# A change to a kernel

A Trainium2 kernel in Tile. Each change is traced through the code before it is run; then its result is given, and at the end why.

## The inputs

From the reference program:

~~~python
D_MODEL = 1024
BATCH = 1
SEQ = 512
DEPTH = 2
N_A = DEPTH // 2
N_B = DEPTH - N_A
GLA_HEADS = 4
GLA_QK = D_MODEL // 2
GLA_V = D_MODEL
GLA_HEAD_K = GLA_QK // GLA_HEADS
GLA_HEAD_V = GLA_V // GLA_HEADS
GATE_RANK = 16
GATE_TAU = 16.0
GLA_CHUNK = 64
GLA_IN = 2 * GLA_QK + 2 * GLA_V + GATE_RANK
SB_HEADS = 16
SB_HEAD_DIM = D_MODEL // SB_HEADS
BLOCK_Q = 128
D_FF = 4 * D_MODEL
DEEPNORM_ALPHA = (2.0 * DEPTH) ** 0.25
DEEPNORM_BETA = (8.0 * DEPTH) ** -0.25
LN_EPS = 1e-5
RMS_EPS = 1e-6
kernel_name = "yoco_gla_stickbreaking_deepnorm"
_drawn_inputs = setup_inputs
def setup_inputs(seed: int = 0) -> dict:
    key = jax.random.key(seed)
    ks = jax.random.split(key, 16)
    nrm = lambda k, shape, s: jax.random.normal(k, shape, jnp.float32) * s
    return {
        "x": nrm(ks[0], (BATCH, SEQ, D_MODEL), 1.0),
        "gla_w_in": nrm(ks[1], (N_A, D_MODEL, GLA_IN), D_MODEL ** -0.5),
        "gla_w_a2": nrm(ks[2], (N_A, GATE_RANK, GLA_QK), GATE_RANK ** -0.5),
        "gla_b_a": nrm(ks[3], (N_A, GLA_QK), 0.1),
        "gla_norm_g": 1.0 + nrm(ks[4], (N_A, GLA_HEAD_V), 0.02),
        "gla_w_o": nrm(ks[5], (N_A, GLA_V, D_MODEL), GLA_V ** -0.5 * DEEPNORM_BETA),
        "kv_w": nrm(ks[6], (D_MODEL, 2 * D_MODEL), D_MODEL ** -0.5),
        "sb_w_q": nrm(ks[7], (N_B, D_MODEL, D_MODEL), D_MODEL ** -0.5),
        "sb_w_o": nrm(ks[8], (N_B, D_MODEL, D_MODEL), D_MODEL ** -0.5 * DEEPNORM_BETA),
        "mlp_w_up": nrm(ks[9], (DEPTH, D_MODEL, D_FF), D_MODEL ** -0.5),
        "mlp_w_down": nrm(ks[10], (DEPTH, D_FF, D_MODEL), D_FF ** -0.5 * DEEPNORM_BETA),
        "ln_g": 1.0 + nrm(ks[11], (DEPTH, 2, D_MODEL), 0.02),
        "ln_b": nrm(ks[12], (DEPTH, 2, D_MODEL), 0.02),
    }
def setup_inputs(seed=0):
    import zlib
    import numpy as np
    out = dict(_drawn_inputs(seed))
    spreads = {}
    factors = {'gla_b_a': 6.289, 'gla_norm_g': 8.0}
    for name, (base, spread) in spreads.items():
        noise = np.random.default_rng([zlib.crc32(name.encode()), seed]).standard_normal(out[name].shape)
        drawn = base * np.exp(spread * noise) if base else spread * noise
        out[name] = __import__('jax').numpy.asarray(drawn.astype(out[name].dtype))
    for name, factor in factors.items():
        out[name] = (out[name] * factor).astype(out[name].dtype)
    return out
~~~

## The kernel

This version passes the check below.

~~~python
import math
from contextlib import ExitStack
import concourse.bass as bass
import concourse.tile as tile
from concourse import mybir
from concourse._compat import with_exitstack
F32 = mybir.dt.float32
F32R = mybir.dt.float32r
I32 = mybir.dt.int32
AF = mybir.ActivationFunctionType
ALU = mybir.AluOpType
P = 128
S = 512
D = 1024
NT = S // P
NK = D // P
DFF = 4096
QK = 512
HV = 256
GH = 4
RANK = 16
CH = 64
SBH = 16
DH = 64
ALPHA = 4.0 ** 0.25
LN_EPS = 1e-5
RMS_EPS = 1e-6
ECAP = 2.0 ** 60
@with_exitstack
def yoco_kernel(ctx: ExitStack, tc: tile.TileContext, x, gla_w_in, gla_w_a2, gla_b_a, gla_norm_g,
                gla_w_o, kv_w, sb_w_q, sb_w_o, mlp_w_up, mlp_w_down, ln_g, ln_b, out):
    nc = tc.nc
    x2 = x[0]
    out2 = out[0]
    w_in = gla_w_in[0]
    const = ctx.enter_context(tc.tile_pool(name="const", bufs=1))
    big = ctx.enter_context(tc.tile_pool(name="big", bufs=1))
    wts = ctx.enter_context(tc.tile_pool(name="wts", bufs=1))
    psp = ctx.enter_context(tc.tile_pool(name="psp", bufs=8, space=bass.MemoryType.PSUM))
    uid = [0]
    def nm(s):
        uid[0] += 1
        return f"{s}{uid[0]}"
    def bank():
        return psp.tile([P, 512], F32, tag="b", name=nm("ps"))
    def row_tile():
        return big.tile([P, D], F32, tag="h", bufs=4, name=nm("h"))
    def unit(dtype):
        return big.tile([P, 4, 512], dtype, tag="T", bufs=8, name=nm("T"))
    def split_piece(src, a):
        raw = wts.tile([P, 1024], F32, tag="raw", bufs=3, name=nm("raw"))
        nc.sync.dma_start(out=raw.rearrange("p (a b) -> p a b", a=a), in_=src)
        hi = wts.tile([P, 1024], F32R, tag="hi", bufs=6, name=nm("hi"))
        nc.scalar.activation(hi, raw, AF.Copy)
        lo = wts.tile([P, 1024], F32R, tag="lo", bufs=6, name=nm("lo"))
        nc.vector.tensor_tensor(lo, raw, hi.bitcast(F32), op=ALU.subtract)
        v = lambda w: w.rearrange("p (a b) -> p a b", a=a)
        return v(hi), v(lo)
    def pieces_512(w, r0, nkt, c0):
        got = []
        for kp in range(nkt // 2):
            hi, lo = split_piece(
                w[r0 + 256 * kp:r0 + 256 * kp + 256, c0:c0 + 512].rearrange("(a p) c -> p a c", p=P), 2)
            got += [(hi[:, 0, :], lo[:, 0, :]), (hi[:, 1, :], lo[:, 1, :])]
        return got
    def piece_128(w, c0):
        hi, lo = split_piece(w[:, c0:c0 + 128].rearrange("(a p) c -> p a c", p=P), 8)
        return [(hi[:, k, :], lo[:, k, :]) for k in range(8)]
    def mm3(ps, a, b, first, last):
        nc.tensor.matmul(ps, lhsT=a[0], rhs=b[0], start=first, stop=False)
        nc.tensor.matmul(ps, lhsT=a[0], rhs=b[1], start=False, stop=False)
        nc.tensor.matmul(ps, lhsT=a[1], rhs=b[0], start=False, stop=last)
    def put(hi, lo, ps):
        nc.scalar.activation(hi, ps, AF.Copy)
        nc.vector.tensor_tensor(lo, ps, hi.bitcast(F32), op=ALU.subtract)
    class Split:
        def __init__(self, n=2):
            self.hi, self.lo = [], []
            for _ in range(n):
                self.grow()
        def grow(self):
            self.hi.append(unit(F32R))
            self.lo.append(unit(F32R))
        def k(self, kt, c0=0, cn=512):
            u, i = divmod(kt, 4)
            return self.hi[u][:, i, c0:c0 + cn], self.lo[u][:, i, c0:c0 + cn]
    def transpose_into(sp, u, t, src):
        ps = bank()
        for i in range(4):
            nc.tensor.transpose(out=ps[:, 128 * i:128 * i + 128], in_=src[:, 128 * i:128 * i + 128], identity=ident)
        c = slice(128 * t, 128 * t + 128)
        put(sp.hi[u][:, :, c], sp.lo[u][:, :, c], ps.rearrange("p (a b) -> p a b", a=4))
    nc.scalar.preload_act_table_set("natural_log_exp_and_others")
    def tri(pool, name, dtype, val, fill, pattern, op, mult, base=0):
        t = pool.tile([P, P], dtype, name=name)
        nc.gpsimd.memset(t, val)
        nc.gpsimd.affine_select(out=t, in_=t, pattern=pattern, compare_op=op, fill=fill, base=base,
                                channel_multiplier=mult)
        return t
    ident = tri(const, "ident", F32, 0.0, 1.0, [[-1, P]], ALU.not_equal, 1)
    mhalf = const.tile([P, GH * NT], F32, name="mhalf")
    nc.gpsimd.memset(mhalf, -0.5)
    def lnvec(l, i):
        g = const.tile([P, D], F32, tag="lng", name=nm("lng"))
        b = const.tile([P, D], F32, tag="lnb", name=nm("lnb"))
        nc.sync.dma_start(out=g, in_=ln_g[l, i].partition_broadcast(P))
        nc.sync.dma_start(out=b, in_=ln_b[l, i].partition_broadcast(P))
        return g, b
    def small(n, tag):
        return const.tile([P, n], F32, tag=tag, bufs=3, name=nm(tag))
    def add_residual(ht, n, ps, first):
        c = slice(512 * n, 512 * n + 512)
        if first:
            nc.vector.scalar_tensor_tensor(ht[:, c], ht[:, c], ALPHA, ps, op0=ALU.mult, op1=ALU.add)
        else:
            nc.vector.tensor_tensor(ht[:, c], ps, ht[:, c], op=ALU.add)
    def layer_norm(ht, vec):
        g, b = vec
        st = const.tile([P, 2, 6], F32, tag="bst", bufs=3, name=nm("bst"))
        for n in range(2):
            nc.vector.bn_stats(out=st[:, n, :], in_=ht[:, 512 * n:512 * n + 512])
        mv = small(2, "mv")
        nc.vector.bn_aggr(out=mv, in_=st)
        ve = small(1, "ve")
        nc.vector.tensor_scalar(ve, mv[:, 1:2], LN_EPS, None, op0=ALU.add)
        rs = small(1, "rs")
        nc.gpsimd.tensor_tensor(rs, ve, mhalf[:, 0:1], op=ALU.pow)
        for n in range(2):
            c = slice(512 * n, 512 * n + 512)
            nc.vector.scalar_tensor_tensor(ht[:, c], ht[:, c], mv[:, 0:1], g[:, c], op0=ALU.subtract, op1=ALU.mult)
        for n in range(2):
            c = slice(512 * n, 512 * n + 512)
            nc.vector.scalar_tensor_tensor(ht[:, c], ht[:, c], rs, b[:, c], op0=ALU.mult, op1=ALU.add)
    def finish(mm, vec, hs, sp):
        def turn(t):
            for u in range(2):
                transpose_into(sp, u, t, hs[t][:, 512 * u:512 * u + 512])
        for t in range(NT):
            mm(t)
            layer_norm(hs[t], vec)
            if t in (1, 2):
                turn(t - 1)
        return [lambda: turn(2), lambda: turn(3)]
    def rows(sp, t, pcs, ks):
        ps = bank()
        for i, k in enumerate(ks):
            mm3(ps, sp.k(k, 128 * t, 128), pcs[i], i == 0, i == len(ks) - 1)
        return ps
    def cols(sp, pcs):
        ps = bank()
        for k in range(8):
            mm3(ps, pcs[k], sp.k(k), k == 0, k == 7)
        return ps
    K8 = range(8)
    gl = tc.tile_pool(name="gla", bufs=1, reuse_waits="tile")
    glp = gl.__enter__()
    amask = tri(glp, "amask", I32, 1, 0.0, [[1, P]], ALU.is_ge, -1)
    onerow = glp.tile([CH, 1], F32, name="onerow")
    nc.gpsimd.memset(onerow, 0.0)
    nc.gpsimd.affine_select(out=onerow, in_=onerow, pattern=[[0, 1]], compare_op=ALU.not_equal, fill=1.0,
                            base=-RANK, channel_multiplier=1)
    def g2():
        return glp.tile([P, 512], F32, tag="g2", bufs=14, name=nm("g"))
    xs = [row_tile() for _ in range(NT)]
    for t in range(NT):
        for n in range(2):
            nc.sync.dma_start(out=xs[t][:, 512 * n:512 * n + 512],
                              in_=x2[128 * t:128 * t + 128, 512 * n:512 * n + 512])
    xT = Split()
    for t in range(NT):
        for u in range(2):
            transpose_into(xT, u, t, xs[t][:, 512 * u:512 * u + 512])
    v0, v1 = unit(F32), unit(F32)
    gmask = glp.tile([P, S], F32, name="gmask")
    nc.gpsimd.memset(gmask, 1.0)
    nc.gpsimd.memset(gmask.rearrange("p (c i) -> p c i", i=CH)[:, :, 0:1], 0.0)
    wa_raw = glp.tile([P, 8, RANK], F32, name="wa_raw")
    nc.sync.dma_start(out=wa_raw, in_=w_in[:, 2 * QK + 2 * D:].rearrange("(a p) c -> p a c", p=P))
    wa = glp.tile([P, 8, P], F32R, name="wa")
    nc.gpsimd.memset(wa.bitcast(F32), 0.0)
    nc.scalar.activation(wa[:, :, 0:RANK], wa_raw, AF.Copy)
    nc.vector.tensor_tensor(wa[:, :, 32:32 + RANK], wa_raw, wa[:, :, 0:RANK].bitcast(F32), op=ALU.subtract)
    a2 = glp.tile([CH, QK], F32, name="a2")
    nc.gpsimd.memset(a2, 0.0)
    nc.sync.dma_start(out=a2[:RANK, :], in_=gla_w_a2[0])
    nc.sync.dma_start(out=a2[RANK:RANK + 1, :], in_=gla_b_a[0:1, :])
    nc.sync.dma_start(out=a2[32:32 + RANK, :], in_=gla_w_a2[0])
    normg = glp.tile([P, HV], F32, name="normg")
    nc.sync.dma_start(out=normg, in_=gla_norm_g[0].partition_broadcast(P))
    pcs = pieces_512(w_in, 0, 8, 2 * QK)
    for t in range(NT):
        ps = rows(xT, t, pcs, K8)
        nc.scalar.activation(v0[:, t, :], ps, AF.Copy)
    ps = bank()
    for k in range(8):
        xh, xl = xT.k(k)
        nc.tensor.matmul(ps, lhsT=wa[:, k, :], rhs=xh, start=(k == 0), stop=False)
        nc.tensor.matmul(ps, lhsT=wa[:, k, :], rhs=xl, start=False, stop=(k == 7))
    a1 = glp.tile([CH, S], F32, name="a1")
    nc.scalar.activation(a1, ps[:CH, :], AF.Identity, bias=onerow)
    pcs = pieces_512(w_in, 0, 8, 2 * QK + 512)
    cs = unit(F32)
    for h in range(GH):
        ps = rows(xT, h, pcs, K8)
        nc.scalar.activation(v1[:, h, :], ps, AF.Copy)
        ps = bank()
        nc.tensor.matmul(ps, lhsT=a2[:, 128 * h:128 * h + 128], rhs=a1, start=True, stop=True)
        e = g2()
        nc.scalar.activation(e, ps, AF.Exp, scale=-1.0)
        nc.vector.tensor_scalar(e, e, ECAP, None, op0=ALU.min)
        nc.scalar.activation(e, e, AF.Ln, bias=1.0)
        nc.vector.scalar_tensor_tensor(e, ps, -1.0, e, op0=ALU.mult, op1=ALU.max)
        nc.vector.tensor_tensor_scan(cs[:, h, :], gmask, e, 0.0, op0=ALU.mult, op1=ALU.add)
    os_ = [row_tile() for _ in range(NT)]
    ss = glp.tile([P, GH, NT], F32, name="ss")
    rstd = glp.tile([P, GH, NT], F32, name="rstd")
    c4 = lambda a: a.rearrange("p (t c i) -> p t c i", c=2, i=CH)
    class Head:
        def __init__(self, h):
            self.h = h
        def decays(self):
            h = self.h
            b = cs[:, h, :]
            b3 = b.rearrange("p (c i) -> p c i", i=CH)
            last = b3[:, :, CH - 1:CH]
            self.e1, self.e2, self.e3 = g2(), g2(), g2()
            nc.vector.tensor_tensor(self.e3.rearrange("p (c i) -> p c i", i=CH), b3,
                                    last.broadcast_to([P, 8, CH]), op=ALU.subtract)
            nc.scalar.activation(self.e2, b, AF.Exp, scale=1.0 / 16.0)
            nc.scalar.activation(self.e3, self.e3, AF.Exp, scale=1.0 / 16.0)
            nc.scalar.activation(self.e1, b, AF.Exp, scale=-1.0 / 16.0)
            dec = glp.tile([P, NT, 2], F32, tag="dec", bufs=2, name=nm("dec"))
            nc.scalar.activation(dec.rearrange("p a (b o) -> p (a b) o", o=1), last, AF.Exp, scale=-1.0 / 16.0)
            self.dec2 = glp.tile([P, NT, 1], F32, tag="dec2", bufs=2, name=nm("dec2"))
            nc.vector.tensor_tensor(self.dec2, dec[:, :, 0:1], dec[:, :, 1:2], op=ALU.mult)
            self.fq = glp.tile([P, NT, 2, 1], F32, tag="fq", bufs=2, name=nm("fq"))
            self.fk = glp.tile([P, NT, 2, 1], F32, tag="fk", bufs=2, name=nm("fk"))
            nc.gpsimd.memset(self.fq, 1.0)
            nc.gpsimd.memset(self.fk, 1.0)
            nc.gpsimd.tensor_copy(out=self.fq[:, :, 1, :], in_=dec[:, :, 0:1])
            nc.gpsimd.tensor_copy(out=self.fk[:, :, 0, :], in_=dec[:, :, 1:2])
        def keys(self):
            ps = cols(xT, piece_128(w_in, QK + 128 * self.h))
            self.kd, self.ke, self.k2 = self.e2, self.e3, g2()
            nc.vector.tensor_tensor(self.ke, ps, self.e3, op=ALU.mult)
            nc.vector.tensor_tensor(self.kd, ps, self.e2, op=ALU.mult)
            nc.vector.tensor_tensor(c4(self.k2), c4(self.ke), self.fk.broadcast_to([P, NT, 2, CH]), op=ALU.mult)
        def queries(self):
            ps = cols(xT, piece_128(w_in, 128 * self.h))
            self.qd, self.q2 = self.e1, g2()
            nc.vector.scalar_tensor_tensor(self.qd, ps, 128.0 ** -0.5, self.e1, op0=ALU.mult, op1=ALU.mult)
            nc.vector.tensor_tensor(c4(self.q2), c4(self.qd), self.fq.broadcast_to([P, NT, 2, CH]), op=ALU.mult)
        def scores(self):
            kd, qd, ke = self.kd, self.qd, self.ke
            kps = bank()
            for t in range(NT - 1):
                c = slice(128 * t, 128 * t + 128)
                nc.tensor.transpose(out=kps[:, c], in_=self.k2[:, c], identity=ident)
            self.kr = g2()
            nc.scalar.activation(self.kr[:, :384], kps[:, :384], AF.Copy)
            aps = bank()
            for t in range(NT):
                c = slice(128 * t, 128 * t + 128)
                nc.tensor.matmul(aps[:, c], lhsT=kd[:, c], rhs=qd[:, c], start=True, stop=True)
                nc.tensor.matmul(aps[0:CH, 128 * t + CH:128 * t + 128], lhsT=ke[:, 128 * t:128 * t + CH],
                                 rhs=qd[:, 128 * t + CH:128 * t + 128], start=True, stop=True)
            self.att = g2()
            nc.gpsimd.memset(self.att, 0.0)
            nc.vector.copy_predicated(self.att.rearrange("p (t c) -> p t c", t=NT),
                                      amask.unsqueeze(1).broadcast_to([P, NT, P]),
                                      aps.rearrange("p (t c) -> p t c", t=NT))
        def outputs(self):
            h = self.h
            vh, vc = (v0, v1)[h // 2], 256 * (h % 2)
            v = lambda t: vh[:, t, vc:vc + HV]
            sts = [None]
            for t in range(NT - 1):
                ups = bank()[:, :HV]
                nc.tensor.matmul(ups, lhsT=self.kr[:, 128 * t:128 * t + 128], rhs=v(t), start=True, stop=True)
                st = glp.tile([P, HV], F32, tag="state", bufs=4, name=nm("state"))
                if t == 0:
                    nc.vector.tensor_copy(out=st, in_=ups)
                else:
                    nc.vector.scalar_tensor_tensor(st, sts[t], self.dec2[:, t, :], ups, op0=ALU.mult, op1=ALU.add)
                sts.append(st)
            for t in range(NT):
                c = slice(128 * t, 128 * t + 128)
                ops = bank()[:, :HV]
                nc.tensor.matmul(ops, lhsT=self.att[:, c], rhs=v(t), start=True, stop=(t == 0))
                if t > 0:
                    nc.tensor.matmul(ops, lhsT=self.q2[:, c], rhs=sts[t], start=False, stop=True)
                junk = glp.tile([P, HV], F32, tag="junk", bufs=2, name=nm("junk"))
                nc.scalar.activation(junk, ops, AF.Square, accum_out=ss[:, h, t:t + 1])
                nc.vector.tensor_tensor(os_[t][:, HV * h:HV * h + HV], ops, normg, op=ALU.mult)
            nc.vector.tensor_scalar(ss[:, h, :], ss[:, h, :], 1.0 / HV, RMS_EPS, op0=ALU.mult, op1=ALU.add)
            nc.gpsimd.tensor_tensor(rstd[:, h, :], ss[:, h, :], mhalf[:, :NT], op=ALU.pow)
    heads = [Head(h) for h in range(GH)]
    heads[0].decays()
    heads[0].keys()
    heads[0].queries()
    for h in range(1, GH):
        heads[h].decays()
        heads[h].keys()
        heads[h - 1].scores()
        heads[h].queries()
        heads[h - 1].outputs()
    onT = Split(0)
    def gate(t, n, pcs):
        ps = rows(xT, t, pcs, K8)
        sg = g2()
        nc.scalar.activation(sg, ps, AF.Silu)
        for j in range(2):
            h = 2 * n + j
            c = slice(HV * h, HV * h + HV)
            nc.vector.scalar_tensor_tensor(os_[t][:, c], os_[t][:, c], rstd[:, h, t:t + 1],
                                           sg[:, HV * j:HV * j + HV], op0=ALU.mult, op1=ALU.mult)
    def turn_gated(t, n):
        transpose_into(onT, n, t, os_[t][:, 512 * n:512 * n + 512])
    pcs = pieces_512(w_in, 0, 8, 2 * QK + D)
    heads[3].scores()
    onT.grow()
    gate(0, 0, pcs)
    heads[3].outputs()
    for t in (1, 2, 3):
        gate(t, 0, pcs)
        turn_gated(t - 1, 0)
    pcs = pieces_512(w_in, 0, 8, 2 * QK + D + 512)
    onT.grow()
    gate(0, 1, pcs)
    turn_gated(3, 0)
    for t in (1, 2, 3):
        gate(t, 1, pcs)
        turn_gated(t - 1, 1)
    tc.keep_in_program_order(nc.scalar.preload_act_table_set("sigmoid_and_others"))
    hs = [row_tile() for _ in range(NT)]
    for t in range(NT):
        nc.sync.dma_start(out=hs[t], in_=x2[128 * t:128 * t + 128, :])
    vec = lnvec(0, 0)
    pcs = pieces_512(gla_w_o[0], 0, 8, 0)
    for t in range(NT):
        add_residual(hs[t], 0, rows(onT, t, pcs, K8), True)
        if t == 0:
            turn_gated(3, 1)
    hT = Split()
    pcs = pieces_512(gla_w_o[0], 0, 8, 512)
    late = finish(lambda t: add_residual(hs[t], 1, rows(onT, t, pcs, K8), True), vec, hs, hT)
    gl.__exit__(None, None, None)
    NG = DFF // 512
    def mlp(l, hT, late, done):
        ml = tc.tile_pool(name=nm("mlp"), bufs=1, reuse_waits="tile")
        mlp_ = ml.__enter__()
        def work():
            return mlp_.tile([P, 512], F32, tag="w2", bufs=6, name=nm("w"))
        def up(g):
            pcs = pieces_512(mlp_w_up[l], 0, 8, 512 * g)
            pss = [bank() for _ in range(4)]
            for c0, cn in ((0, 256), (256, 256)) if g == 0 else ((0, 512),):
                for k in range(8):
                    if g == 0 and c0 == 0 and k == 6:
                        for f in late:
                            f()
                    for f in range(4):
                        mm3(pss[f][:, c0:c0 + cn], tuple(w[:, 128 * f:128 * f + 128] for w in pcs[k]),
                            hT.k(k, c0, cn), k == 0, k == 7)
            sq = Split(1)
            for f in range(4):
                r, s2 = work(), work()
                nc.scalar.activation(r, pss[f], AF.Relu)
                nc.vector.tensor_tensor(s2, pss[f], r, op=ALU.mult)
                put(sq.hi[0][:, f, :], sq.lo[0][:, f, :], s2)
            return sq
        def down(g, sq):
            pcs = [pieces_512(mlp_w_down[l], 512 * g, 4, 512 * n) for n in range(2)]
            def mm(t, n):
                add_residual(hs[t], n, rows(sq, t, pcs[n], range(4)), g == 0)
            if g < NG - 1:
                for n in range(2):
                    for t in range(NT):
                        mm(t, n)
                return None
            def both(t):
                mm(t, 0)
                mm(t, 1)
            return done(both)
        sqs = [up(0)]
        for g in range(NG):
            if g + 1 < NG:
                sqs.append(up(g + 1))
            got = down(g, sqs[g])
        ml.__exit__(None, None, None)
        return got
    vec = lnvec(0, 1)
    h2T = Split(0)
    def done0(mm):
        h2T.grow()
        h2T.grow()
        return finish(mm, vec, hs, h2T)
    late = mlp(0, hT, late, done0)
    sbx = tc.tile_pool(name="sb", bufs=1, reuse_waits="tile")
    sbp = sbx.__enter__()
    low = sbp.tile([P, 5 * P], F32, name="low")
    nc.gpsimd.memset(low, 0.0)
    for c0 in (0, P):
        nc.gpsimd.affine_select(out=low[:, c0:c0 + P], in_=low[:, c0:c0 + P], pattern=[[1, P]],
                                compare_op=ALU.is_gt, fill=-1.0e30, base=-(P - 1), channel_multiplier=1)
    lows = (low[:, P:5 * P], low[:, 0:4 * P], low[:, P:3 * P])
    begin = sbp.tile([P, 6 * P], F32, name="begin")
    nc.gpsimd.memset(begin, 0.0)
    nc.gpsimd.memset(begin[:, 256:257], 1.0)
    begins = (begin[:, 256:768], begin[:, 128:640], begin[:, 0:512])
    vs = [unit(F32), unit(F32)]
    for n in range(2):
        pcs = pieces_512(kv_w, 0, 8, D + 512 * n)
        for t in range(NT):
            nc.scalar.activation(vs[n][:, t, :], rows(h2T, t, pcs, K8), AF.Copy)
            if n == 0 and t < 2:
                late[t]()
    A0, A1 = slice(0, DH), slice(DH, P)
    HALVES = ((A0, A1), (A1, A0))
    class Pair:
        def __init__(self, p):
            self.p = p
        def keys(self):
            ps = cols(h2T, piece_128(kv_w, P * self.p))
            self.kh = sbp.tile([P, 2, S], F32R, tag="kh", bufs=2, name=nm("kh"))
            self.kl = sbp.tile([P, S], F32R, tag="kl", bufs=2, name=nm("kl"))
            for a, (own, other) in enumerate(HALVES):
                nc.scalar.activation(self.kh[own, a, :], ps[own, :], AF.Copy)
                nc.vector.tensor_tensor(self.kl[own, :], ps[own, :], self.kh[own, a, :].bitcast(F32), op=ALU.subtract)
                nc.scalar.activation(self.kh[other, a, :], ps[own, :], AF.Copy)
        def queries(self):
            ps = cols(h2T, piece_128(sb_w_q[0], P * self.p))
            self.qs = sbp.tile([P, 2, S], F32R, tag="qs", bufs=2, name=nm("qs"))
            for a, (own, other) in enumerate(HALVES):
                nc.scalar.activation(self.qs[own, a, :], ps[own, :], AF.Copy, scale=DH ** -0.5)
                nc.vector.scalar_tensor_tensor(self.qs[other, a, :], ps[own, :], DH ** -0.5,
                                               self.qs[own, a, :].bitcast(F32), op0=ALU.mult, op1=ALU.subtract)
        def weights(self):
            self.ws = []
            for kind, segs in ((0, ((0, 3, 0),)), (1, ((0, 2, 0), (0, 0, 384))), (0, ((1, 3, 0),)),
                               (1, ((1, 2, 0), (1, 0, 384))), (2, ((0, 1, 0), (1, 1, 256)))):
                zs = {a: bank() for a in {a for a, _, _ in segs}}
                for a, i, f in segs:
                    own = HALVES[a][0]
                    n = P * (i + 1)
                    q = self.qs[:, a, P * i:P * i + P]
                    z = zs[a][:, f:f + n]
                    nc.tensor.matmul(z, lhsT=q, rhs=self.kh[:, a, 0:n], start=True, stop=False)
                    nc.tensor.matmul(z, lhsT=q[own], rhs=self.kl[own, 0:n], start=False, stop=True)
                r = sbp.tile([P, S + 1], F32, tag="r", bufs=3, name=nm("r"))
                sg = sbp.tile([P, S], F32, tag="sg", bufs=2, name=nm("sg"))
                w = sbp.tile([P, S], F32, tag="w", bufs=5, name=nm("w"))
                nc.gpsimd.memset(r[:, 0:1], 1.0)
                rb = r[:, 1:S + 1]
                if len(zs) == 1:
                    nc.vector.tensor_tensor(rb, zs[segs[0][0]][:, ::-1], lows[kind], op=ALU.add)
                else:
                    for a, i, f in segs:
                        n = P * (i + 1)
                        nc.vector.tensor_tensor(rb[:, S - f - n:S - f], zs[a][:, f:f + n][:, ::-1], lows[kind], op=ALU.add)
                nc.scalar.activation(sg, rb, AF.Sigmoid)
                nc.scalar.activation(rb, rb, AF.Sigmoid, scale=-1.0)
                nc.vector.tensor_tensor_scan(rb, rb, begins[kind], 1.0, op0=ALU.mult, op1=ALU.max)
                nc.vector.tensor_tensor(w, sg[:, ::-1], r[:, 0:S][:, ::-1], op=ALU.mult)
                self.ws.append((segs, w))
        def turn(self):
            self.wt = [sbp.tile([P, 13 * P], F32, tag="wt", bufs=2, name=nm("wt")) for _ in range(2)]
            for segs, w in self.ws:
                ps = bank()
                for b in range(4):
                    nc.tensor.transpose(out=ps[:, P * b:P * b + P], in_=w[:, P * b:P * b + P], identity=ident)
                for a, i, f in segs:
                    wt = self.wt[a]
                    base = wt[:, P * i:P * i + P]
                    to = bass.AP(base.tensor, base.offset, [list(base.ap[0]), [3 * P, i + 1], [1, P]])
                    nc.scalar.activation(to, ps[:, f:f + P * (i + 1)].rearrange("p (a b) -> p a b", b=P), AF.Copy)
        def outputs(self, hi, lo):
            ops = bank()
            for j in range(NT):
                n = P * (NT - j)
                for a in range(2):
                    hd = 2 * self.p + a
                    nc.tensor.matmul(ops[HALVES[a][0], P * j:512],
                                     lhsT=vs[hd // 8][:, j, DH * (hd % 8):DH * (hd % 8) + DH],
                                     rhs=self.wt[a][:, 512 * j:512 * j + n], start=(j == 0), stop=(j == NT - 1),
                                     skip_group_check=True)
            put(hi, lo, ops)
    NP = SBH // 2
    pairs = [Pair(p) for p in range(NP)]
    oA = Split(1)
    parts = [(oA.hi[0][:, i, :], oA.lo[0][:, i, :]) for i in range(4)]
    vec = lnvec(1, 0)
    pairs[0].keys()
    pairs[0].queries()
    pairs[0].weights()
    for p in range(NP):
        if p + 1 < NP:
            pairs[p + 1].keys()
            pairs[p + 1].queries()
        else:
            for n in range(2):
                pcs = pieces_512(sb_w_o[0], 0, 4, 512 * n)
                for t in range(NT):
                    add_residual(hs[t], n, rows(oA, t, pcs, range(4)), True)
        pairs[p].turn()
        if p + 1 < NP:
            pairs[p + 1].weights()
        if p in (4, 6):
            u = unit(F32R)
            parts += [(u[:, i, :], u[:, 2 + i, :]) for i in range(2)]
        pairs[p].outputs(*parts[p])
    pcs = [pieces_512(sb_w_o[0], 512, 4, 512 * n) for n in range(2)]
    h3T = Split()
    def part2(t):
        c = slice(P * t, P * t + P)
        pss = [bank(), bank()]
        for k in range(4):
            for n in range(2):
                mm3(pss[n], tuple(o[:, c] for o in parts[4 + k]), pcs[n][k], k == 0, k == 3)
        for n in range(2):
            add_residual(hs[t], n, pss[n], False)
    late = finish(part2, vec, hs, h3T)
    sbx.__exit__(None, None, None)
    vec2 = lnvec(1, 1)
    def done1(mm):
        for t in range(NT):
            mm(t)
            layer_norm(hs[t], vec2)
            for n in range(2):
                nc.sync.dma_start(out=out2[128 * t:128 * t + 128, 512 * n:512 * n + 512],
                                  in_=hs[t][:, 512 * n:512 * n + 512])
    mlp(1, h3T, late, done1)
_INS = ['x', 'gla_w_in', 'gla_w_a2', 'gla_b_a', 'gla_norm_g', 'gla_w_o', 'kv_w', 'sb_w_q', 'sb_w_o',
        'mlp_w_up', 'mlp_w_down', 'ln_g', 'ln_b']
_OUTS = [((1, 512, 1024), 'float32')]
def kernel(**inputs):
    import numpy as _np
    import concourse.bacc as _bacc
    import concourse.tile as _tile
    from concourse import mybir as _mybir
    from concourse.bass_utils import run_bass_kernel_spmd as _run
    nc = _bacc.Bacc("TRN2", target_bir_lowering=False, num_devices=1)
    arrays, args = {}, []
    for name in _INS:
        a = _np.ascontiguousarray(inputs[name])
        arrays[f"in_{name}_dram"] = a
        args.append(nc.dram_tensor(f"in_{name}_dram", a.shape, _mybir.dt.from_np(a.dtype), kind="ExternalInput").ap())
    for i, (shape, dtype) in enumerate(_OUTS):
        dt = _mybir.dt.from_np(_np.dtype(dtype))
        args.append(nc.dram_tensor(f"out_{i}_dram", shape, dt, kind="ExternalOutput").ap())
    with _tile.TileContext(nc) as tc:
        yoco_kernel(tc, *args)
    r = _run(nc, [arrays], core_ids=[0])
    got = tuple(r.results[0][f"out_{i}_dram"] for i in range(len(_OUTS)))
    return got[0]
~~~

## The check

Each version is built for the chip and then run in the instruction-level simulator with its race detector on. The run must end, and the outputs must be finite and agree with the reference within bounds. A version can fail by a data race, a semaphore race, a deadlock, NaN or inf, wrong values, a read of memory that it has not written, or a refusal by the build. The simulator fills memory that was never written with NaN and refuses most reads of bytes that still belong to an earlier tile. Tile gives a tile its slot at its first write; tiles of one tag take their slots in the order in which the code first writes them, while other ready work may be reordered; a deadlock over slots is found when the kernel is built.

## Change 1, to the kernel above

~~~diff
--- before.py
+++ after.py
@@ -47,20 +47,22 @@
         return big.tile([P, D], F32, tag="h", bufs=4, name=nm("h"))
     def unit(dtype):
         return big.tile([P, 4, 512], dtype, tag="T", bufs=8, name=nm("T"))
-    def split_piece(src, a):
+    low_eng = [nc.vector]
+    def split_piece(src, a, pin=False):
         raw = wts.tile([P, 1024], F32, tag="raw", bufs=3, name=nm("raw"))
-        nc.sync.dma_start(out=raw.rearrange("p (a b) -> p a b", a=a), in_=src)
+        v = lambda w: w.rearrange("p (a b) -> p a b", a=a)
+        nc.sync.dma_start(out=v(raw), in_=src)
         hi = wts.tile([P, 1024], F32R, tag="hi", bufs=6, name=nm("hi"))
-        nc.scalar.activation(hi, raw, AF.Copy)
+        keep = tc.keep_in_program_order if pin else lambda ins: ins
+        keep(nc.scalar.activation(hi, raw, AF.Copy))
         lo = wts.tile([P, 1024], F32R, tag="lo", bufs=6, name=nm("lo"))
-        nc.vector.tensor_tensor(lo, raw, hi.bitcast(F32), op=ALU.subtract)
-        v = lambda w: w.rearrange("p (a b) -> p a b", a=a)
+        keep(low_eng[0].tensor_tensor(lo, raw, hi.bitcast(F32), op=ALU.subtract))
         return v(hi), v(lo)
-    def pieces_512(w, r0, nkt, c0):
+    def pieces_512(w, r0, nkt, c0, pin=False):
         got = []
         for kp in range(nkt // 2):
             hi, lo = split_piece(
-                w[r0 + 256 * kp:r0 + 256 * kp + 256, c0:c0 + 512].rearrange("(a p) c -> p a c", p=P), 2)
+                w[r0 + 256 * kp:r0 + 256 * kp + 256, c0:c0 + 512].rearrange("(a p) c -> p a c", p=P), 2, pin)
             got += [(hi[:, 0, :], lo[:, 0, :]), (hi[:, 1, :], lo[:, 1, :])]
         return got
     def piece_128(w, c0):
@@ -108,47 +110,81 @@
         return g, b
     def small(n, tag):
         return const.tile([P, n], F32, tag=tag, bufs=3, name=nm(tag))
-    def add_residual(ht, n, ps, first):
-        c = slice(512 * n, 512 * n + 512)
-        if first:
-            nc.vector.scalar_tensor_tensor(ht[:, c], ht[:, c], ALPHA, ps, op0=ALU.mult, op1=ALU.add)
-        else:
-            nc.vector.tensor_tensor(ht[:, c], ps, ht[:, c], op=ALU.add)
-    def layer_norm(ht, vec):
-        g, b = vec
-        st = const.tile([P, 2, 6], F32, tag="bst", bufs=3, name=nm("bst"))
-        for n in range(2):
-            nc.vector.bn_stats(out=st[:, n, :], in_=ht[:, 512 * n:512 * n + 512])
-        mv = small(2, "mv")
-        nc.vector.bn_aggr(out=mv, in_=st)
-        ve = small(1, "ve")
-        nc.vector.tensor_scalar(ve, mv[:, 1:2], LN_EPS, None, op0=ALU.add)
-        rs = small(1, "rs")
-        nc.gpsimd.tensor_tensor(rs, ve, mhalf[:, 0:1], op=ALU.pow)
-        for n in range(2):
-            c = slice(512 * n, 512 * n + 512)
-            nc.vector.scalar_tensor_tensor(ht[:, c], ht[:, c], mv[:, 0:1], g[:, c], op0=ALU.subtract, op1=ALU.mult)
-        for n in range(2):
-            c = slice(512 * n, 512 * n + 512)
-            nc.vector.scalar_tensor_tensor(ht[:, c], ht[:, c], rs, b[:, c], op0=ALU.mult, op1=ALU.add)
+    class Rows:
+        def __init__(self):
+            self.h = row_tile()
+        def add(self, n, ps, first, last=False):
+            h = self.h[:, 512 * n:512 * n + 512]
+            if first:
+                nc.vector.scalar_tensor_tensor(h, h, ALPHA, ps, op0=ALU.mult, op1=ALU.add)
+            else:
+                nc.vector.tensor_tensor(h, ps, h, op=ALU.add)
+            if last:
+                if n == 0:
+                    self.st = const.tile([P, 2, 6], F32, tag="bst", bufs=5, name=nm("bst"))
+                nc.vector.bn_stats(out=self.st[:, n, :], in_=h)
+        def stats(self):
+            mv = small(2, "mv")
+            nc.vector.bn_aggr(out=mv, in_=self.st)
+            ve = small(1, "ve")
+            nc.vector.tensor_scalar(ve, mv[:, 1:2], LN_EPS, None, op0=ALU.add)
+            rs = small(1, "rs")
+            nc.gpsimd.tensor_tensor(rs, ve, mhalf[:, 0:1], op=ALU.pow)
+            self.mean, self.rs = mv[:, 0:1], rs
+        def norm(self, vec, slow=False):
+            g, b = vec
+            mean, rs = self.mean, self.rs
+            off = small(1, "off")
+            nc.vector.scalar_tensor_tensor(off, mean, -1.0, rs, op0=ALU.mult, op1=ALU.mult)
+            for n in range(2):
+                c = slice(512 * n, 512 * n + 512)
+                h = self.h[:, c]
+                nc.scalar.activation(h, h, AF.Identity, bias=off, scale=rs)
+                if n == 0 or slow:
+                    nc.gpsimd.scalar_tensor_tensor(h, h, 1.0, g[:, c], op0=ALU.mult, op1=ALU.mult)
+                    nc.gpsimd.scalar_tensor_tensor(h, h, 1.0, b[:, c], op0=ALU.mult, op1=ALU.add)
+                else:
+                    nc.vector.tensor_tensor(h, h, g[:, c], op=ALU.mult)
+                    nc.vector.tensor_tensor(h, h, b[:, c], op=ALU.add)
+        def norm_fast(self, vec, done):
+            g, b = vec
+            mean, rs = self.mean, self.rs
+            parts = ((nc.vector, 0, 384), (nc.gpsimd, 640, 384), (nc.vector, 384, 256))
+            for eng, c0, cn in parts:
+                h = self.h[:, c0:c0 + cn]
+                eng.scalar_tensor_tensor(h, h, mean, g[:, c0:c0 + cn], op0=ALU.subtract, op1=ALU.mult)
+            for eng, c0, cn in parts:
+                h = self.h[:, c0:c0 + cn]
+                eng.scalar_tensor_tensor(h, h, rs, b[:, c0:c0 + cn], op0=ALU.mult, op1=ALU.add)
+                done(slice(c0, c0 + cn))
     def finish(mm, vec, hs, sp):
         def turn(t):
             for u in range(2):
-                transpose_into(sp, u, t, hs[t][:, 512 * u:512 * u + 512])
+                transpose_into(sp, u, t, hs[t].h[:, 512 * u:512 * u + 512])
+        def mid(t):
+            if t > 0:
+                hs[t - 1].norm(vec)
+            if t == 3:
+                turn(1)
         for t in range(NT):
-            mm(t)
-            layer_norm(hs[t], vec)
-            if t in (1, 2):
-                turn(t - 1)
+            mm(t, lambda: mid(t))
+            hs[t].stats()
+            if t == 2:
+                turn(0)
+        hs[NT - 1].norm(vec)
         return [lambda: turn(2), lambda: turn(3)]
-    def rows(sp, t, pcs, ks):
+    def rows(sp, t, pcs, ks, mid=None):
         ps = bank()
         for i, k in enumerate(ks):
+            if mid and i == 4:
+                mid()
             mm3(ps, sp.k(k, 128 * t, 128), pcs[i], i == 0, i == len(ks) - 1)
         return ps
-    def cols(sp, pcs):
+    def cols(sp, pcs, mid=None):
         ps = bank()
         for k in range(8):
+            if mid and k == 4:
+                mid()
             mm3(ps, pcs[k], sp.k(k), k == 0, k == 7)
         return ps
     K8 = range(8)
@@ -161,16 +197,22 @@
                             base=-RANK, channel_multiplier=1)
     def g2():
         return glp.tile([P, 512], F32, tag="g2", bufs=14, name=nm("g"))
-    xs = [row_tile() for _ in range(NT)]
+    xs, pcs, pss = [], [], []
+    xT = Split()
+    v0, v1 = unit(F32), unit(F32)
     for t in range(NT):
-        for n in range(2):
-            nc.sync.dma_start(out=xs[t][:, 512 * n:512 * n + 512],
-                              in_=x2[128 * t:128 * t + 128, 512 * n:512 * n + 512])
-    xT = Split()
-    for t in range(NT):
+        xs.append(row_tile())
+        for u in range(2):
+            nc.sync.dma_start(out=xs[t][:, 512 * u:512 * u + 512],
+                              in_=x2[128 * t:128 * t + 128, 512 * u:512 * u + 512])
+        pcs += pieces_512(w_in, 256 * t, 2, 2 * QK, True)
+        pss.append(bank())
         for u in range(2):
             transpose_into(xT, u, t, xs[t][:, 512 * u:512 * u + 512])
-    v0, v1 = unit(F32), unit(F32)
+        for j, k in [(j, k) for j in range(t) for k in (2 * t, 2 * t + 1)] + [(t, k) for k in range(2 * t + 2)]:
+            mm3(pss[j], xT.k(k, 128 * j, 128), pcs[k], k == 0, k == 7)
+    for t in range(NT):
+        nc.scalar.activation(v0[:, t, :], pss[t], AF.Copy)
     gmask = glp.tile([P, S], F32, name="gmask")
     nc.gpsimd.memset(gmask, 1.0)
     nc.gpsimd.memset(gmask.rearrange("p (c i) -> p c i", i=CH)[:, :, 0:1], 0.0)
@@ -187,10 +229,6 @@
     nc.sync.dma_start(out=a2[32:32 + RANK, :], in_=gla_w_a2[0])
     normg = glp.tile([P, HV], F32, name="normg")
     nc.sync.dma_start(out=normg, in_=gla_norm_g[0].partition_broadcast(P))
-    pcs = pieces_512(w_in, 0, 8, 2 * QK)
-    for t in range(NT):
-        ps = rows(xT, t, pcs, K8)
-        nc.scalar.activation(v0[:, t, :], ps, AF.Copy)
     ps = bank()
     for k in range(8):
         xh, xl = xT.k(k)
@@ -332,18 +370,18 @@
         gate(t, 1, pcs)
         turn_gated(t - 1, 1)
     tc.keep_in_program_order(nc.scalar.preload_act_table_set("sigmoid_and_others"))
-    hs = [row_tile() for _ in range(NT)]
+    hs = [Rows() for _ in range(NT)]
     for t in range(NT):
-        nc.sync.dma_start(out=hs[t], in_=x2[128 * t:128 * t + 128, :])
+        nc.sync.dma_start(out=hs[t].h, in_=x2[128 * t:128 * t + 128, :])
     vec = lnvec(0, 0)
     pcs = pieces_512(gla_w_o[0], 0, 8, 0)
     for t in range(NT):
-        add_residual(hs[t], 0, rows(onT, t, pcs, K8), True)
+        hs[t].add(0, rows(onT, t, pcs, K8), True, True)
         if t == 0:
             turn_gated(3, 1)
     hT = Split()
     pcs = pieces_512(gla_w_o[0], 0, 8, 512)
-    late = finish(lambda t: add_residual(hs[t], 1, rows(onT, t, pcs, K8), True), vec, hs, hT)
+    late = finish(lambda t, mid: hs[t].add(1, rows(onT, t, pcs, K8, mid), True, True), vec, hs, hT)
     gl.__exit__(None, None, None)
     NG = DFF // 512
     def mlp(l, hT, late, done):
@@ -372,17 +410,20 @@
         def down(g, sq):
             pcs = [pieces_512(mlp_w_down[l], 512 * g, 4, 512 * n) for n in range(2)]
             def mm(t, n):
-                add_residual(hs[t], n, rows(sq, t, pcs[n], range(4)), g == 0)
+                hs[t].add(n, rows(sq, t, pcs[n], range(4)), g == 0, g == NG - 1)
             if g < NG - 1:
                 for n in range(2):
                     for t in range(NT):
                         mm(t, n)
                 return None
-            def both(t):
+            def both(t, mid):
                 mm(t, 0)
+                mid()
                 mm(t, 1)
             return done(both)
+        low_eng[0] = nc.gpsimd
         sqs = [up(0)]
+        low_eng[0] = nc.vector
         for g in range(NG):
             if g + 1 < NG:
                 sqs.append(up(g + 1))
@@ -428,8 +469,8 @@
                 nc.scalar.activation(self.kh[own, a, :], ps[own, :], AF.Copy)
                 nc.vector.tensor_tensor(self.kl[own, :], ps[own, :], self.kh[own, a, :].bitcast(F32), op=ALU.subtract)
                 nc.scalar.activation(self.kh[other, a, :], ps[own, :], AF.Copy)
-        def queries(self):
-            ps = cols(h2T, piece_128(sb_w_q[0], P * self.p))
+        def queries(self, mid=None):
+            ps = cols(h2T, piece_128(sb_w_q[0], P * self.p), mid)
             self.qs = sbp.tile([P, 2, S], F32R, tag="qs", bufs=2, name=nm("qs"))
             for a, (own, other) in enumerate(HALVES):
                 nc.scalar.activation(self.qs[own, a, :], ps[own, :], AF.Copy, scale=DH ** -0.5)
@@ -492,17 +533,20 @@
     vec = lnvec(1, 0)
     pairs[0].keys()
     pairs[0].queries()
+    pairs[1].keys()
     pairs[0].weights()
+    pairs[1].queries()
     for p in range(NP):
-        if p + 1 < NP:
-            pairs[p + 1].keys()
-            pairs[p + 1].queries()
+        if p + 2 < NP:
+            pairs[p + 2].keys()
+            pairs[p + 2].queries(pairs[p].turn)
         else:
-            for n in range(2):
-                pcs = pieces_512(sb_w_o[0], 0, 4, 512 * n)
-                for t in range(NT):
-                    add_residual(hs[t], n, rows(oA, t, pcs, range(4)), True)
-        pairs[p].turn()
+            n = p - (NP - 2)
+            pcs = pieces_512(sb_w_o[0], 0, 4, 512 * n)
+            for t in range(NT):
+                hs[t].add(n, rows(oA, t, pcs, range(4)), True)
+                if t == 2:
+                    pairs[p].turn()
         if p + 1 < NP:
             pairs[p + 1].weights()
         if p in (4, 6):
@@ -511,24 +555,31 @@
         pairs[p].outputs(*parts[p])
     pcs = [pieces_512(sb_w_o[0], 512, 4, 512 * n) for n in range(2)]
     h3T = Split()
-    def part2(t):
+    def part2(t, mid):
         c = slice(P * t, P * t + P)
         pss = [bank(), bank()]
-        for k in range(4):
-            for n in range(2):
-                mm3(pss[n], tuple(o[:, c] for o in parts[4 + k]), pcs[n][k], k == 0, k == 3)
+        for n, k in ((0, 0), (0, 1), (0, 2), (1, 0), (0, 3), (1, 1), (1, 2), (1, 3)):
+            if (n, k) == (0, 3):
+                mid()
+            mm3(pss[n], tuple(o[:, c] for o in parts[4 + k]), pcs[n][k], k == 0, k == 3)
         for n in range(2):
-            add_residual(hs[t], n, pss[n], False)
+            hs[t].add(n, pss[n], False, True)
     late = finish(part2, vec, hs, h3T)
     sbx.__exit__(None, None, None)
     vec2 = lnvec(1, 1)
     def done1(mm):
         for t in range(NT):
-            mm(t)
-            layer_norm(hs[t], vec2)
-            for n in range(2):
-                nc.sync.dma_start(out=out2[128 * t:128 * t + 128, 512 * n:512 * n + 512],
-                                  in_=hs[t][:, 512 * n:512 * n + 512])
+            def store(c):
+                nc.sync.dma_start(out=out2[128 * t:128 * t + 128, c], in_=hs[t].h[:, c])
+            def mid():
+                if t > 0:
+                    hs[t - 1].norm(vec2, True)
+                    for n in range(2):
+                        c = slice(512 * n, 512 * n + 512)
+                        nc.sync.dma_start(out=out2[128 * t - 128:128 * t, c], in_=hs[t - 1].h[:, c])
+            mm(t, mid)
+            hs[t].stats()
+        hs[NT - 1].norm_fast(vec2, store)
     mlp(1, h3T, late, done1)
 _INS = ['x', 'gla_w_in', 'gla_w_a2', 'gla_b_a', 'gla_norm_g', 'gla_w_o', 'kv_w', 'sb_w_q', 'sb_w_o',
         'mlp_w_up', 'mlp_w_down', 'ln_g', 'ln_b']
~~~

### Trace

1. The diff, hunk by hunk.
- `split_piece`/`pieces_512`: a `pin` flag wraps the `hi` and `lo` instructions in `keep_in_program_order`; the `lo` engine comes from `low_eng[0]`. Tags `raw` (3), `hi` (6), `lo` (6).
- `Rows` replaces `add_residual`/`layer_norm`: `bst` goes to 5 slots, new tag `off` (3), `norm` on ScalarE, GpSimd and VectorE, `norm_fast`; `finish` delays each norm; `rows`/`cols` take `mid`.
- GLA start: x loads, weight pieces, transposes and the `v0` matmuls are interleaved over four open banks `pss`.
- The old `v0` loop is removed.
- `hs` become `Rows`; `add(..., last)` issues `bn_stats`.
- `mlp`: `both(t, mid)`; `up(0)` splits `lo` on GpSimd.
- `Pair.queries(mid)`; the pair loop runs keys and queries two pairs ahead. Tags `kh`, `kl`, `qs`, `wt` (2), `w` (5).
- `part2` reorders its matmuls; `done1` delays norms and stores.

2. GLA start, indices. `pieces_512(w_in, 256 * t, 2, ...)` yields two entries per trip, so `pcs[2t]`, `pcs[2t+1]` are rows 256t to 256t+255.
- t=0: (0,0), (0,1).
- t=1: (0,2), (0,3), then (1,0..3).
- t=3: j=0..2 with k=6,7, then (3,0..7).

Each `pss[j]` sees k=0..7 ascending, with `k == 0` starting the group. `xT.k(k, 128 * j, 128)` reads token block j, which both `transpose_into` calls of trip j wrote earlier.

3. Slots there. Four pieces are live of 6 `hi`/`lo` slots. Four `pss` banks are held and two transient transpose banks are freed by `put`, within 8. Each group owns its bank, so no `start` clears another group's written-bits. Tag `T` holds four `xT` units plus `v0` at this point. The pinned ScalarE and VectorE instructions depend only on their DMA, and `raw` frees after `lo`. No cycle forms from the printed lines.

4. `bst`: who writes `self.st` before `bn_aggr`? It is allocated under `if n == 0` with `last`. GLA: all four n=0 adds come first, giving four live tiles of 5, then each n=1 add and `stats`. `down` at g=7: `mm(t, 0)` allocates, `mm(t, 1)` fills the second half. `part2` adds n=0 then n=1 with `last=True`. Both halves are written in each case, after the final addition into `h`.

5. Delayed norm and the 3-slot tags. `mv` and `rs` of tile t-1 are read in `mid(t)`, before `hs[t].stats()`, so at most two are live. `rows` calls `mid` at `i == 4`, reached with `K8`; `down` calls `rows` over `range(4)` without `mid` and `both` calls it directly. `turn(0)` follows t=2, after norm(0) in `mid(1)`. `turn(1)` in `mid(3)` follows norm(1) in `mid(2)`. `turn(2)` and `turn(3)` in `late` follow `hs[NT - 1].norm(vec)`. Every transposed row is normalised exactly once. Arithmetic: `h*rs + off` with `off = -mean*rs`, times g, plus b, is the layer norm.

6. Operand legality. New GpSimd work: `scalar_tensor_tensor` on `h`, `g`, `b`, with `mean`, `rs` as scalars, all SBUF; no PSUM operand. `low_eng[0].tensor_tensor(lo, raw, hi.bitcast(F32))` on GpSimd is SBUF only, but its output is `F32R`. Whether GpSimd accepts `scalar_tensor_tensor` or a float32r output, the Trainium skill does not say. Both remain open as a build refusal, the `scalar_tensor_tensor` first met at `hs[0].norm(vec)`. `AF.Identity` with `[P, 1]` scale and bias is legal: the Trainium skill page "ScalarE: Activation LUTs" states that both may be per-partition pointers and that identity sits in every table set.

7. Does the two-ahead pair loop exhaust `kh`, `kl`, `qs` (2 slots each)? Program order:
- Prologue: keys0, queries0, keys1, weights0, queries1. `kh` holds pairs 0 and 1; `qs` the same.
- p=0: keys2 needs the slot of `kh`0, whose last readers are the z matmuls of weights0, already issued. queries2 needs `qs`0, likewise released by weights0. Then weights1, outputs0.
- p=3: keys5 and queries5 take the slots of pair 3, read by weights3 in trip p=2.
- p=5: keys7, queries7 take pair 5's slots, read in trip p=4.

The freeing reader precedes the new first write in every trip, so two slots suffice.

8. `w` (5) and `wt` (2). weights(p) fills all five `w`. `turn(p)` runs as `mid` of queries(p+2), before weights(p+1), so the five slots are released by transposes issued earlier. `wt` of pair p is read by outputs(p) at the end of trip p; `turn(p+1)` writes in the next trip. For p=6 and p=7 `turn` runs at `t == 2`, ahead of weights7 and outputs. `turn` inside the `cols` group opens five further banks one after another, each freed by its ScalarE copies, beside the one open bank; total at most 6 of 8.

9. The moved `sb_w_o` half. p=6 gives n=0 and p=7 gives n=1; `oA` holds parts 0..3, written by outputs0..3. Each half of `hs[t].h` gets `ALPHA` once, then `part2` adds with `first=False`. Tag `T` at p=6: `h2T` 4, `vs` 2, `oA` 2 made 8 at p=4, where `u` is a ninth. This count is checked against the new order: the last reader of `h2T` is queries7, now in trip p=5, while outputs4 writes `u` in trip p=4.

10. Resolving that count. Live `T` tiles at p=4: `h2T.hi[0]`, `lo[0]`, `hi[1]`, `lo[1]`, `vs[0]`, `vs[1]`, `oA.hi[0]`, `oA.lo[0]`. `vs[hd // 8]` with hd=2p+a gives `vs[0]` for p=0..3 only, so `vs[0]` is released after outputs3 and `u` of p=4 takes it. Step 9's ninth tile is therefore the eighth. At p=6 the second `u` takes an `h2T` slot, free since p=5. `h3T` needs four: three remaining `h2T` slots plus `vs[1]` and `oA`, all released before `finish`.

11. `part2`. n=0 runs k=0,1,2,3 and n=1 runs k=0,1,2,3, each in its own bank, `start` on k=0. `mid` adds at most two banks. `hi` slots: each `pieces_512(..., 4, ...)` is two pieces, four live of 6.

12. `done1`. `mid` norms and stores rows 128t-128 to 128t for t=1..3, covering tiles 0..2. `store` closes over `t`, which is 3 after the loop, matching `hs[NT - 1]`. The parts cover 0..383, 640..1023 and 384..639: all 1024 columns, once each. `(h - mean)*g*rs + b` is correct. Ordering between engines on `h` comes from Tile's tracking of the named slices.

13. Space. Growth is two `bst` slots and three `off` slots, 224 bytes a partition; no sum is formed.

14. Weighing. No slot cycle, unwritten read or index fault follows from the printed lines. The riskiest new access is the first write of `self.kh` for pair p+2 into a 2-slot tag; `pairs[p + 1].weights()` in the preceding trip, and `pairs[0].weights()` in the prologue, release that slot first. The open risk is a build refusal of the GpSimd instructions of step 6, which the printed lines cannot settle, then a deadlock from the pinned order. The forecast is a pass.

Verdict before the run: it passes the check (chance of passing: 66 in 100).

### Result

The version was refused by the build.

~~~text
ValueError: I-1620: Engine Pool is invalid for TensorScalarPtr instruction. Must be DVE. A scalar_tensor_tensor runs only on the Vector engine (DVE), and the compiler refuses the program. Use nc.vector.scalar_tensor_tensor
  line 180, in rows: mid()
  line 170, in <lambda>: mm(t, lambda: mid(t))
  line 166, in mid: hs[t - 1].norm(vec)
  line 144, in norm: nc.gpsimd.scalar_tensor_tensor(h, h, 1.0, g[:, c], op0=ALU.mult, op1=ALU.mult)
~~~

## Trying a fix

Step 6 of the trace left this refusal open and step 14 weighed it. The message settles it: engine Pool is invalid for `TensorScalarPtr`, and `scalar_tensor_tensor` must run on DVE. It is met at `hs[t - 1].norm(vec)` in `mid(t)`, on the first GpSimd line of `norm`; the next line and `norm_fast` hold the same slip. In `norm` the scalar is 1.0, so `tensor_tensor` suffices. In `norm_fast` ScalarE can apply `rs` and `off` first.

~~~diff
--- before.py
+++ after.py
@@ -142,6 +142,6 @@
                 nc.scalar.activation(h, h, AF.Identity, bias=off, scale=rs)
                 if n == 0 or slow:
-                    nc.gpsimd.scalar_tensor_tensor(h, h, 1.0, g[:, c], op0=ALU.mult, op1=ALU.mult)
-                    nc.gpsimd.scalar_tensor_tensor(h, h, 1.0, b[:, c], op0=ALU.mult, op1=ALU.add)
+                    nc.gpsimd.tensor_tensor(h, h, g[:, c], op=ALU.mult)
+                    nc.gpsimd.tensor_tensor(h, h, b[:, c], op=ALU.add)
                 else:
                     nc.vector.tensor_tensor(h, h, g[:, c], op=ALU.mult)
@@ -150,11 +150,20 @@
             g, b = vec
             mean, rs = self.mean, self.rs
-            parts = ((nc.vector, 0, 384), (nc.gpsimd, 640, 384), (nc.vector, 384, 256))
-            for eng, c0, cn in parts:
+            off = small(1, "off")
+            nc.vector.scalar_tensor_tensor(off, mean, -1.0, rs, op0=ALU.mult, op1=ALU.mult)
+            parts = ((True, 0, 384), (False, 640, 384), (True, 384, 256))
+            for dve, c0, cn in parts:
                 h = self.h[:, c0:c0 + cn]
-                eng.scalar_tensor_tensor(h, h, mean, g[:, c0:c0 + cn], op0=ALU.subtract, op1=ALU.mult)
-            for eng, c0, cn in parts:
+                if dve:
+                    nc.vector.scalar_tensor_tensor(h, h, mean, g[:, c0:c0 + cn], op0=ALU.subtract, op1=ALU.mult)
+                else:
+                    nc.scalar.activation(h, h, AF.Identity, bias=off, scale=rs)
+                    nc.gpsimd.tensor_tensor(h, h, g[:, c0:c0 + cn], op=ALU.mult)
+            for dve, c0, cn in parts:
                 h = self.h[:, c0:c0 + cn]
-                eng.scalar_tensor_tensor(h, h, rs, b[:, c0:c0 + cn], op0=ALU.mult, op1=ALU.add)
+                if dve:
+                    nc.vector.scalar_tensor_tensor(h, h, rs, b[:, c0:c0 + cn], op0=ALU.mult, op1=ALU.add)
+                else:
+                    nc.gpsimd.tensor_tensor(h, h, b[:, c0:c0 + cn], op=ALU.add)
                 done(slice(c0, c0 + cn))
     def finish(mm, vec, hs, sp):
~~~

No `scalar_tensor_tensor` is left on GpSimd, and `tensor_tensor` already runs there for `rs`. The arithmetic stays the layer norm: `h*rs + off`, times `g`, plus `b`. The fourth `off` of a block reuses one of three slots after its reader has been issued. The first refusal may hide another, at the float32r output of `lo` on GpSimd in `up(0)`, or a deadlock from the pinned order. Neither follows from the printed lines, so a pass is likelier than not. Chance of passing: 77 in 100.

The patched version passed the check.

The run confirms that the build accepts the patched lines and the outputs agree; the patched version was not run on a chip. The patch cures the fault for the check. It gives up one thing: in `norm_fast` the columns 640 to 1023 now pass through ScalarE first, so GpSimd's part waits for `off` and that activation. No run tested the two edits singly, so the `norm_fast` hunk alone is not proven.

## Why change 1 failed

The rule comes from the message of the build: a `scalar_tensor_tensor` is built only for VectorE, wherever its operands lie. Before the change every such instruction was issued through `nc.vector`, and the only elementwise `tensor_tensor` work on GpSimd was the `pow` for `rs` and `rstd`. The `norm_fast` lines come later in the build, which stopped before them; the same rule covers them.

On a chip. The build refuses this version, so no program exists and nothing reaches a chip.

The trace in hindsight. Step 6 reached the line and its first use, `hs[0].norm(vec)`, but left open "Whether GpSimd accepts `scalar_tensor_tensor`". Step 14 named that refusal as the open risk and still forecast a pass. The printed code pointed the other way: before the change every `scalar_tensor_tensor` was on `nc.vector`, and step 6 held no source for the new pairing. The float32r `lo` on GpSimd and the pinned order both remain in the patched version, so they were no faults under the check.

Three smaller statements were off. Step 3: `v0` is first written after the loop, so only four `T` slots are held during it. Step 3 also says that the pinned instructions depend only on their DMA, but the `lo` instruction on VectorE also reads `hi`, which ScalarE writes. Step 8: only the `turn` of p=6 runs ahead of weights7; the `turn` of p=7 follows `pairs[7].weights()`, issued in trip p=6, and reads the `w` tiles that it wrote.

To carry over. When a change moves an instruction to another engine, check the instruction kind against that engine as well as the operands' memory: `scalar_tensor_tensor` builds only on VectorE, while `tensor_tensor` on SBUF operands built on GpSimd here. An instruction and engine pairing that neither the passing code nor a page supports should weigh towards a refusal.
